# A change to a kernel

A Trainium2 kernel in raw Bass. Each change is traced through the code before it is run; then its result is given, and at the end why.

## The inputs

From the reference program:

~~~python
D_MODEL = 1024
BATCH = 1
SEQ = 1024
DEPTH = 1
D_MIX = D_MODEL
ATTN_HEADS = 8
ATTN_KV_HEADS = 2
ATTN_HEAD_DIM = 64
ATTN_GROUP = ATTN_HEADS // ATTN_KV_HEADS
WINDOW = 128
BLOCK = 128
N_BUCKETS = 32
MAX_DISTANCE = 128
GDN_HEADS = 4
GDN_HEAD_DIM = 128
CONV_K = 5
CHUNK = 64
N_DIR = 2
D_FF = 4 * D_MODEL
EPS = 1e-6
ATTN_Q = ATTN_HEADS * ATTN_HEAD_DIM
ATTN_KV = ATTN_KV_HEADS * ATTN_HEAD_DIM
GDN_W = GDN_HEADS * GDN_HEAD_DIM
D_IN = ATTN_Q + 2 * ATTN_KV + 4 * GDN_W + 2 * N_DIR * GDN_HEADS
SPLIT_POINTS = (ATTN_Q,
                ATTN_Q + ATTN_KV,
                ATTN_Q + 2 * ATTN_KV,
                ATTN_Q + 2 * ATTN_KV + 3 * GDN_W,
                ATTN_Q + 2 * ATTN_KV + 4 * GDN_W,
                ATTN_Q + 2 * ATTN_KV + 4 * GDN_W + N_DIR * GDN_HEADS)
FOX_HEADS = 8
FOX_HEAD_DIM = 64
FOX_WIDTH = FOX_HEADS * FOX_HEAD_DIM
DIFF_HEADS = 4
DIFF_QK_DIM = 64
DIFF_V_DIM = 2 * DIFF_QK_DIM
DIFF_WIDTH = DIFF_HEADS * DIFF_V_DIM
N_BRANCHES = 2
def setup_inputs(seed=0):
    out = dict(first_inputs(seed))
    for name, value in second_inputs(seed + 1).items():
        if name != "x":
            out[name + "_2"] = value
    return out
def setup_inputs(seed=0):
    import zlib
    import numpy as np
    out = dict(_drawn_inputs(seed))
    spreads = {}
    factors = {'norm_mix_w': 3.206,
     'attn_sink': 64.0,
     'gdn_norm_w': 5.08,
     'norm_ffn_w': 7.595,
     'lambda_q1_2': 64.0,
     'lambda_k1_2': 5.27,
     'lambda_q2_2': 36.08,
     'lambda_k2_2': 27.096}
    for name, (base, spread) in spreads.items():
        noise = np.random.default_rng([zlib.crc32(name.encode()), seed]).standard_normal(out[name].shape)
        drawn = base * np.exp(spread * noise) if base else spread * noise
        out[name] = __import__('jax').numpy.asarray(drawn.astype(out[name].dtype))
    for name, factor in factors.items():
        out[name] = (out[name] * factor).astype(out[name].dtype)
    return out
~~~

## The kernel

This version passes the check below. Parts that the changes do not touch are left out, as marked.

~~~python
import math
from contextlib import ExitStack
import numpy as np
import concourse.bass as bass
from concourse import mybir
ACT = mybir.ActivationFunctionType
ALU = mybir.AluOpType
F32 = mybir.dt.float32
F32R = mybir.dt.float32r
BF16 = mybir.dt.bfloat16
AX_X = mybir.AxisListType.X
P = 128
S, D = 1024, 1024
NT = S // P
KT = D // P
H8, HD = 8, 64
GH, GD = 4, 128
# ... lines 18 to 25 left out
BLK = 16
# ... lines 27 to 29 left out
(N_ATT, N_CONV, N_Z, N_AB, N_OUT1, N_FFN, N_FOX, N_FGT, N_ZA, N_GA, N_QB, N_VB, N_ZB, N_GB, N_BR, N_OUT2, N_END) = (
    0, 6, 18, 22, 23, 31, 95, 107, 108, 112, 122, 130, 134, 138, 144, 152, 160)
# ... lines 32 to 39 left out
V_MIX, V_FFN, V_FIN, V_PRE, V_POST, V_GDN, V_SUB, V_CONV = 0, 8, 16, 24, 32, 40, 41, 42
V_ROWS = V_CONV + 12 * CONV
# ... lines 42 to 77 left out
def build(nc, a, out):
    ctx = ExitStack()
    with ctx:
        used = []
        def sb(name, shape, dt, at):
            size = int(np.prod(shape[1:])) * (2 if dt == BF16 else 4)
            assert at * 1024 + size <= 212832, name
            used.append(name)
            return nc.alloc_sbuf_tensor_at(name, list(shape), dt, offset=16512 + int(at * 1024))
# ... lines 87 to 92 left out
        def late_sem(name, taken=[0]):
            taken[0] += 1
            return spent[taken[0] - 1]
        def dram(name, shape):
            return nc.dram_tensor(name, list(shape), F32, kind="Internal").ap()
        hT = sb("hT", [P, KT, S], F32, 0)
# ... lines 99 to 110 left out
        pv = sb("pv", [P, V_ROWS], F32, K0 + 3)
# ... lines 112 to 115 left out
        diagb = sb("diagb", [P, P], BF16, K0 + 4.5)
        identb = sb("identb", [P, P], BF16, K0 + 4.75)
# ... lines 118 to 125 left out
        R = 128
# ... lines 127 to 132 left out
        PS = ctx.enter_context(nc.psum_tensor("PS", [P, 8, 512], F32))
        def pair(s):
            return PS[:, 2 * s:2 * s + 2, :].rearrange("p b n -> p (b n)")
# ... lines 136 to 139 left out
        ps_free = sem("ps_free")
        bar = sem("phase_done")
# ... lines 142 to 152 left out
        def load_tile(sp, n, slot, src):
            if not (isinstance(n, int) and n < 2):
                sp.wait_ge(w_ready, n - 1)
            dst = Wraw[:, slot, :, 0:src.shape[-1]]
# ... lines 157 to 159 left out
        def load_group(sp, n0, count, w, c0, loop=True):
# ... lines 161 to 172 left out
        def load_range(sp, n0, n1):
            for first, count, name, c0, r0 in stream:
                lo, hi = max(n0, first), min(n1, first + count)
                w = a[name][r0:r0 + D, :]
                if hi - lo > 2:
                    even = (hi - lo) // 2 * 2
                    load_group(sp, lo, even, w, c0 + (lo - first) * P)
                    lo += even
                if hi > lo:
                    load_group(sp, lo, hi - lo, w, c0 + (lo - first) * P, loop=False)
# ... lines 183 to 234 left out
        def fill_quota(step, part, steps, tiles):
            at = [(2 * step + part + i) * 48 * tiles // (2 * steps) for i in range(2)]
            return at[1] - at[0]
        def fill_halves(step, steps, tiles):
            lo, hi = step * 48 * tiles // steps, (step + 1) * 48 * tiles // steps
# ... lines 240 to 333 left out
        def pe_phase0(pe):
# ... lines 335 to 349 left out
            spread_rows(pe, pair(3)).then_inc(ms_done, 1)
        def act_phase0(act):
            for half in range(2):
# ... lines 353 to 358 left out
                if half:
                    act.wait_ge(eps_ok, 1)
                    act.activation(ss[:, 0:NT], ss[:, 0:NT], ACT.Sqrt, scale=1.0 / D, bias=eps[:, 0:1]).then_inc(root_done, 1)
                for g in BY_ACT:
                    if g // KT == half:
                        act.wait_ge(xT_done, g + 1)
                        act.activation(hT[:, g % KT, half * 512:half * 512 + 512], PS[:, g % 4], ACT.Copy).then_inc(xT_act, 1)
        def dve_phase0(dve):
# ... lines 367 to 371 left out
            for g in BY_DVE:
                half, k = g // KT, g % KT
                dve.wait_ge(xT_done, g + 1)
                dve.tensor_copy(hT[:, k, half * 512:half * 512 + 512], PS[:, g % 4]).then_inc(xT_dve, 1)
# ... lines 376 to 395 left out
        oh_in, relb_ok, line_ps, line_sb, line_out, bias_in = [mixer_sem(x) for x in (
            "oh_in", "relb_ok", "line_ps", "line_sb", "line_out", "bias_in")]
        att_out = [mixer_sem("att_out0"), mixer_sem("att_out1")]
# ... lines 399 to 403 left out
        def band(n):
            lo, hi = max(n - 1, 0), min(n + 2, NT)
# ... lines 406 to 414 left out
        def sp_phase1(sp):
            sp.dma_start(onehot[:], a["consts"][0:33, C_OH:C_OH + 512]).then_inc(oh_in, 16)
            sp.dma_start(relb[0:32, :], a["rel_bias"]).then_inc(oh_in, 16)
            sp.dma_start(x_scr, hT[:]).then_inc(spill, 16)
# ... lines 419 to 427 left out
            sp.wait_ge(x_ready, KT)
            sp.dma_start(bias[:], bass.AP(line_scr.tensor, 127, [[H8 * 512 - 1, P], [512, H8], [1, 3 * P]])).then_inc(bias_in, 16)
            load_group(sp, N_CONV, 16, a["w_in"], QKV0)
            load_tile(sp, N_AB, N_AB % 2, cols(a["w_in"], AB0, 16)).then_inc(w_in[N_AB % 2], 16)
        def pool_phase1(pool):
# ... lines 433 to 443 left out
            pool.wait_ge(x_ready, KT)
# ... lines 445 to 454 left out
        def pe_phase1(pe):
# ... lines 456 to 460 left out
            pe.wait_ge(ps_free, 6)
# ... lines 462 to 470 left out
            def scores(u):
                n, h = divmod(u, H8)
                lo, hi, _, _ = band(n)
# ... lines 474 to 476 left out
                pe.matmul(PS[:, 2 + u % 2, 0:(hi - lo) * P], attT[rows_, h % 4, n * P:(n + 1) * P],
                          attT[rows_, 4, lo * P:hi * P], start=True, stop=True).then_inc(w_s, 1)
            def turn(u):
                lo, hi, _, _ = band(u // H8)
# ... lines 481 to 486 left out
            def values(u):
                n, h = divmod(u, H8)
                lo, hi, _, _ = band(n)
# ... lines 490 to 525 left out
        def act_phase1(act):
            split_act(act, 0)
            act.wait_ge(spill, 16)
            for j in range(6):
                act.wait_ge(mm_done, j + 1)
                act.activation(attT[:, j], pair(j % 2), ACT.Copy, scale=-0.125 if j < 4 else 1.0).then_inc(ps_free, 1)
                if j == 1:
                    act.wait_ge(line_ps, 1)
                    act.activation(line[:], PS[0:H8, 4, :], ACT.Copy).then_inc(line_sb, 1)
# ... lines 535 to 538 left out
            def evict(m):
# ... lines 540 to 550 left out
                act.activation(cpad[f % 2][rows_, 2 + 512 * b:514 + 512 * b], PS[rows_, b, :],
                               ACT.Silu if 12 <= f < 16 else ACT.Copy).then_inc(ps_free if b else half_free, 1)
                if b and f >= 12:
                    act.wait_ge(half_free, f + 1)
                    act.wait_ge(ps_free, n + 1)
                    if f < 16:
                        act.dma_start(z_scr[f - 12], cpad[f % 2][:, 2:S + 2]).then_inc(z_out[f % 2], 16)
                    else:
                        act.sem_inc(ab_sb, 1)
            def exps(u):
                lo, hi, _, _ = band(u // H8)
                act.wait_ge(w_red, u + 1)
                act.activation(wS[:, u % 2, 0:(hi - lo) * P], wS[:, u % 2, 0:(hi - lo) * P], ACT.Exp,
                               bias=negm[:, u:u + 1], scale=-1.0, accum_out=sums[:, u:u + 1]).then_inc(w_exp, 1)
            def copy_out(n):
# ... lines 566 to 568 left out
                act.activation(aO[:, n % 2], PS[:, 7], ACT.Copy).then_inc(w_out, 1)
# ... lines 570 to 592 left out
        def dve_phase1(dve):
# ... lines 594 to 599 left out
            def conv(f, tap):
                w = pv[:, V_CONV + 12 * tap + f:V_CONV + 12 * tap + f + 1]
                x = cpad[f % 2][:, tap:tap + S]
                if tap == 0:
                    dve.wait_ge(ps_free, N_CONV + f + 1)
                    dve.wait_ge(half_free, f + 1)
                    dve.tensor_scalar(Craw[:, f], x, w, None, ALU.mult)
                else:
                    dve.drain()
                    ins = dve.scalar_tensor_tensor(Craw[:, f], x, w, Craw[:, f], ALU.mult, ALU.add)
                    if tap == CONV - 1:
                        ins.then_inc(conv_done, 1)
            def maxes(u):
                n, h = divmod(u, H8)
                lo, hi, c0, c1 = band(n)
# ... lines 615 to 620 left out
            def copies(u):
                lo, hi, _, _ = band(u // H8)
# ... lines 623 to 700 left out
        def sp_phase3(sp):
# ... lines 702 to 704 left out
            for scr in (wy_scr, wt_scr):
                sp.dma_start(bass.AP(scr.tensor, 0, [[4 * GH * MAT // P, P], [1, 4 * GH * MAT // P]]),
                             oacc[:].rearrange("p t c -> p (t c)")[:, 0:4 * GH * MAT // P]).then_inc(zeros_out, 16)
# ... lines 708 to 710 left out
            for p in range(NT // 2):
                for d in range(2):
                    for e in range(2):
                        t = 2 * p + e if d == 0 else NT - 1 - 2 * p - e
                        m = (2 * d + e) * GH * NB
                        sp.dma_start(blk_beta[m:m + GH * NB, p], bass.AP(
                            beta_scr.tensor, (8 * t + 4 * d) * P, [[BLK, GH * NB], [1, BLK]])).then_inc(beta_in, 16)
# ... lines 718 to 753 left out
        def act_phase3(act):
# ... lines 755 to 764 left out
            act.activation(betaT[:], PS[0:NT * 8, 7, 384:512], ACT.Copy).then_inc(g_eg, 1)
            for t in range(NT + 1):
                if t < NT:
# ... lines 768 to 772 left out
                    act.activation(Craw[:, 8:12, t * P:(t + 1) * P], heads(PS[:, b + 2]), ACT.Copy).then_inc(t_v, 1)
                    act.wait_ge(t_ss, t + 1)
                    act.activation(nrm[:, t], nrm[:, t], ACT.Sqrt, bias=eps[:, 0:1]).then_inc(t_root, 1)
                if t >= 1:
                    act.wait_ge(t_back, t)
                    act.activation(Craw[:, 4:8, (t - 1) * P:t * P], heads(PS[:, 6]), ACT.Copy).then_inc(t_kT, 1)
# ... lines 779 to 809 left out
        kg, _ = units("kg", 96)
        dec, _ = units("dec", 104)
        gl, _ = units("gl", 112)
        kd, _ = units("kd", R + 64)
# ... lines 814 to 819 left out
        def two(x):
            return [mixer_sem(f"{x}_{d}") for d in range(2)]
# ... lines 822 to 1023 left out
        def act_phase4(act):
# ... lines 1025 to 1034 left out
            for p in range(NP2):
                for n in range(NL):
                    for e, d in four:
                        act.wait_ge(d_ut[d], 2 * (NL * p + n) + e + 1)
                        act.activation(U_of(p, e, d), heads(bank(d, 2 + e)), ACT.Copy).then_inc(d_u[d], 1)
                for e, d in four:
                    act.wait_ge(d_wt[d], 2 * p + e + 1)
                    act.activation(wTn[e][d], heads(bank(d, 2 + e)), ACT.Copy, scale=-1.0).then_inc(d_wtn[d], 1)
                for e, d in four:
                    act.wait_ge(d_v[d], 2 * p + e + 1)
                    act.activation(W_of(p, e, d), heads(bank(d, 0)), ACT.Copy).then_inc(d_vn[d], 1)
                if p + 2 < NP2:
                    decays(p + 2)
        def dve_phase4(dve):
# ... lines 1049 to 1058 left out
            def solve(p):
# ... lines 1060 to 1064 left out
                for d in range(2):
                    m = slice(d * half, (d + 1) * half)
                    g = blkG[m].rearrange("p j i -> p i j") if d == 0 else blkG[m]
                    ins = dve.scalar_tensor_tensor(blkA[m], g, -1.0, blk_beta[m, p].unsqueeze(2).to_broadcast([half, BLK, BLK]),
                                                   ALU.mult, ALU.mult)
                ins.then_inc(blk_scaled, 1)
# ... lines 1071 to 1085 left out
            def levels(p, solving):
                dve.drain()
                for n in range(LV0, LEVELS):
# ... lines 1089 to 1097 left out
                    for e, d in four:
                        dve.wait_ge(d_wx[d], i + e + 1)
                        w = W_of(p, e, d).rearrange("p h (b two c) -> p h b two c", two=2, c=1 << n)[:, :, :, d, :]
                        dve.tensor_tensor(w, w, bank(d, e)[:, 0:256].rearrange(
                            "p (h b c) -> p h b c", **shape), ALU.subtract).then_inc(d_w[d], 1)
# ... lines 1103 to 1131 left out
        on = sb("on", [P, 2, 512], F32, 23)
# ... lines 1133 to 1149 left out
        def act_phase5(act):
            for t in range(NT):
# ... lines 1152 to 1157 left out
                act.activation(XBh[:, :, t * P:(t + 1) * P], heads(yg[:, t % 2]), ACT.Copy).then_inc(p_hi, 1)
# ... lines 1159 to 1164 left out
        def dve_phase5(dve):
            dve.wait_ge(z_back, 16)
            def scale(t):
# ... lines 1168 to 1188 left out
        def sp_phase6(sp):
            sp.dma_start(hT[:], x_scr).then_inc(x_back, 16)
# ... lines 1191 to 1197 left out
        def dve_phase6(dve):
            dve.wait_ge(x_back, 16)
            for j in range(8):
                n = N_OUT1 + j
                dve.wait_ge(mm_done, n + 1)
                dve.tensor_tensor(hT[:, j], hT[:, j], pair(n % 2), ALU.add).then_inc(ps_free, 1)
# ... lines 1204 to 1206 left out
        def act_phase6(act):
            for j in range(8):
                act.wait_ge(ps_free, N_OUT1 + j + 1)
                if j >= 3:
                    act.wait_ge(sq_used, j - 2)
                act.activation(acc[:] if j == 0 else sq[:, j % 2], hT[:, j], ACT.Square).then_inc(sq_done, 1)
# ... lines 1213 to 1215 left out
        f_sq, f_hi, f_ready = late_sem("ffn_squared"), late_sem("ffn_hi"), late_sem("ffn_ready")
# ... lines 1217 to 1220 left out
        def pe_phase7(pe):
# ... lines 1222 to 1224 left out
            spread_rows(pe, pair(3)).then_inc(ms_done, 1)
            hidden = [(k, Fh[:, k], Fl[:, k]) for k in range(8)]
            def second(q):
                pe.wait_ge(f_ready, q * 8 + 7)
                pe.sem_inc(f_taken, 1)
# ... lines 1230 to 1247 left out
        def act_phase7(act):
            act.wait_ge(col_done, 1)
            act.activation(sp2[:, 0:8], PS[:, 4, 0:8], ACT.Sqrt, scale=1.0 / D, bias=eps[:, 0:1]).then_inc(root_done, 1)
            split_act(act, 8)
            def first(q):
                for j in range(8):
                    act.wait_ge(mm_done, q * 16 + (N_FFN + j + 1))
                    act.wait_ge(f_read, q * 8 + (j + 1))
                    if j == 0:
                        act.wait_ge(ps_free, q * 16 + N_FFN)
                    act.activation(rbuf[:], pair((N_FFN + j) % 2), ACT.Relu).then_inc(ps_free, 1)
                    act.wait_ge(f_sq, q * 8 + (j + 1))
                    act.activation(Fh[:, j], rbuf[:], ACT.Copy).then_inc(f_hi, 1)
# ... lines 1261 to 1263 left out
            for j in range(8):
                act.wait_ge(ps_free, N_FOX - 8 + j + 1)
                if j >= 3:
                    act.wait_ge(sq_used, 7 + j - 2)
                act.activation(facc[0][:] if j == 0 else fsq[0][:, j % 2], hT[:, j], ACT.Square)
                act.activation(facc[1][:] if j == 0 else fsq[1][:, j % 2], hT[:, j], ACT.Square,
                               scale=pv[:, V_FIN + j:V_FIN + j + 1]).then_inc(sq_done, 1)
        f_read = late_sem("ffn_buffer_free")
        f_taken = late_sem("ffn_quarter_taken")
        def dve_phase7(dve):
# ... lines 1274 to 1277 left out
            dve.tensor_tensor(sp2[:, 32:40], pv[:, V_FIN:V_FIN + KT], pv[:, V_PRE:V_PRE + KT], ALU.mult)
            dve.wait_ge(ms_done, 2)
            split_dve(dve, 8, pv[:, V_FFN:V_FFN + KT], pair(3))
            dve.sem_inc(f_read, 1)
            def first(q):
                for j in range(8):
                    dve.wait_ge(ps_free, q * 16 + (N_FFN + j + 1))
                    dve.tensor_tensor(rbuf[:], rbuf[:], rbuf[:], ALU.mult).then_inc(f_sq, 1)
                    dve.wait_ge(f_hi, q * 8 + (j + 1))
                    dve.tensor_tensor(Fl[:, j], rbuf[:], Fh[:, j].bitcast(F32), ALU.subtract).then_inc(f_ready, 1)
                    dve.wait_ge(f_ready, q * 8 + (j + 1))
                    dve.sem_inc(f_read, 1)
            with dve.Fori(0, 3) as q:
                first(q)
                for j in range(8):
                    dve.wait_ge(mm_done, q * 16 + (N_FFN + 8 + j + 1))
                    dve.tensor_tensor(hT[:, j], hT[:, j], pair((N_FFN + j) % 2), ALU.add).then_inc(ps_free, 1)
                dve.drain()
            first(3)
            for j in range(8):
                dve.wait_ge(mm_done, N_FOX - 8 + j + 1)
                dve.tensor_tensor(hT[:, j], hT[:, j], pair((N_FFN + j) % 2), ALU.add).then_inc(ps_free, 1)
                if j:
                    dve.wait_ge(sq_done, 8 + j + 1)
                    for i in range(2):
# ... lines 1303 to 1309 stand in the diff
            load_range(sp, N_FOX + 2, N_FOX + 8)
            sp.wait_ge(h_final, 1)
            sp.dma_start(x_scr, hT[:]).then_inc(spill, 16)
            load_range(sp, N_FOX + 8, N_ZA + 2)
        def pool_phase9(pool):
            split(pool, N_FOX + 2, N_ZA + 2)
        h_final, m2_done = late_sem("h_final"), late_sem("second_norm_sum")
        dg1 = sb("dg1", [P, S], F32, R + 72)
        def pe_phase9(pe):
# ... lines 1319 to 1325 left out
            product_two(pe, N_FOX, model, lambda k: pe.wait_ge(x_ready, 16 + k + 1))
# ... lines 1327 to 1330 left out
            pairs(pe, N_FOX + 2, 10, lambda n, j, slot: product(pe, n, slot, model))
            product(pe, N_FGT, N_FGT % 2, model)
        def act_phase9(act):
            act.wait_ge(col_done, 2)
            act.activation(sp2[:, 8:16], PS[:, 4, 0:8], ACT.Sqrt, scale=1.0 / D, bias=eps[:, 0:1]).then_inc(root_done, 1)
            act.wait_ge(m2_done, 1)
            act.activation(sp2[:, 16:24], sp2[:, 16:24], ACT.Sqrt, scale=1.0 / D, bias=eps[:, 0:1]).then_inc(root_done, 1)
            split_act(act, 16)
# ... lines 1339 to 1347 stand in the diff
        def dve_phase9(dve):
            r1, m2, r12 = sp2[:, 8:16], sp2[:, 16:24], sp2[:, 24:32]
            dve.wait_ge(root_done, 3)
            dve.reciprocal(r1, r1)
# ... lines 1352 to 1361 left out
            dve.tensor_tensor(facc[0][:].rearrange("p (t c) -> p t c", c=P), spread, r12.unsqueeze(2).to_broadcast([P, NT, P]),
                              ALU.mult).then_inc(acc_done, 1)
            dve.tensor_tensor(dg1[:].rearrange("p (t c) -> p t c", c=P), spread, r1.unsqueeze(2).to_broadcast([P, NT, P]),
                              ALU.mult).then_inc(acc_done, 1)
# ... lines 1366 to 1374 stand in the diff
        sel = sb("sel", [H8, H8 * P], F32, R + 48)
        diagf = sb("diagf", [P, P], F32, R + 52)
        sel_in = late_sem("sel_in")
        v_t, v_c, l_x, l_ln, l_ones = [late_sem(x) for x in ("vals_turned", "vals_copied", "lf_x", "lf_ln", "lf_ones")]
# ... lines 1379 to 1384 stand in the diff
                if t >= 2:
                    pe.wait_ge(v_c, base + t - 1)
                for j in range(4):
                    mm = pe.transpose(PS[:, t % 2, j * P:(j + 1) * P], vT[:, j, t * P:(t + 1) * P], ident[:])
                mm.then_inc(v_t, 1)
        def copy_values(act, base):
            for t in range(NT):
                act.wait_ge(v_t, base + t + 1)
                act.activation(vtok[:, t], PS[:, t % 2], ACT.Copy).then_inc(v_c, 1)
        def pe_phase10(pe):
            turn_values(pe, VaT, 0)
        def act_phase10(act):
# ... lines 1397 to 1399 left out
            act.activation(lf[:, 1], lf[:, 1], ACT.Exp, scale=-1.0)
# ... lines 1401 to 1403 left out
        def dve_phase10(dve):
            dve.tensor_scalar(lf[:, 0], fT[:], bfg[:, 0:1], None, ALU.add).then_inc(l_x, 1)
            dve.memset(lf[:, 2], 1.0)
            dve.tensor_copy(identb[:], ident[:])
            dve.wait_ge(sel_in, 32)
            dve.tensor_copy(diagb[:], diagf[:])
# ... lines 1410 to 1412 left out
            dve.tensor_tensor(lf[:, 1], lf[:, 0], lf[:, 1], ALU.subtract)
# ... lines 1414 to 1420 left out
        f_s, f_red, f_exp, f_t, f_pt, f_pv, f_cb, f_cbc, f_norm = [late_sem("fox_" + x) for x in (
            "scores", "max", "exp", "pT", "pT_copied", "pv", "c_spread", "c_copied", "normed")]
        gate_out = [late_sem("gate_out0"), late_sem("gate_out1")]
        UF = H8 * NT
        def pieces(i):
            return [(c, min(4, i + 1 - 4 * c)) for c in range(i // 4 + 1)]
        first_piece = [0]
        for u in range(UF):
            first_piece.append(first_piece[-1] + len(pieces(u % NT)))
        FOX_STEPS = first_piece[-1]
# ... lines 1431 to 1437 stand in the diff
            fill = fill_product(pe, FOX_FILL, F_FOX)
            def fill_in(step, part):
                for _ in range(fill_quota(step, part, FOX_STEPS, len(FOX_FILL))):
                    next(fill)
            def spread(h, half, p):
                if p:
                    pe.wait_ge(f_pt, p)
                if half or h:
                    pe.wait_ge(f_cbc, 2 * h + half)
                pe.matmul(PS[:, 6], sel[:, h * P:(h + 1) * P], cum[:, half * 512:(half + 1) * 512],
# ... lines 1448 to 1462 stand in the diff
                    pe.wait_ge(f_exp, u + 1)
                if p >= 1:
                    pe.wait_ge(f_pt, p)
                pe.wait_ge(f_cbc, spreads)
# ... lines 1467 to 1470 left out
            def values(u, c, w):
# ... lines 1472 to 1476 left out
                for b in range(w):
                    k = 4 * c + b
                    mm = pe.matmul(PS[:, 7, i * HD:(i + 1) * HD], aPT[:, p % 2, b * P:(b + 1) * P],
                                   vtok[:, k, h * HD:(h + 1) * HD], start=(k == 0), stop=(k == i))
# ... lines 1481 to 1485 left out
            for u in range(UF):
                h, i = divmod(u, NT)
                for c, w in pieces(i):
# ... lines 1489 to 1501 left out
        def act_phase11(act):
            def spread_copy(h, half):
# ... lines 1504 to 1506 left out
                act.activation(cB[:, h % 2, half * 512:(half + 1) * 512], PS[:, 6], ACT.Copy).then_inc(f_cbc, 1)
# ... lines 1508 to 1515 left out
            for u in range(UF):
                h, i = divmod(u, NT)
                for c, w in pieces(i):
# ... lines 1519 to 1523 left out
                    for m in fill_halves(p, FOX_STEPS, len(FOX_FILL)):
                        fill_evict(act, N_ZA, F_FOX, m, gbuf, lambda j: z_scr[j] if j < 4 else gate_scr[j - 4], gate_out, 0)
            for s in range(2):
                act.wait_ge(gate_out[s], 8 * len(FOX_FILL))
        def dve_phase11(dve):
            def maxes(u):
                h, i = divmod(u, NT)
                w = (i + 1) * P
                dve.wait_ge(f_s, u + 1)
# ... lines 1533 to 1536 left out
                dve.tensor_tensor_reduce(aS[:, u % 2, 0:w], pair(1 + u % 2)[:, 0:w], cB[:, h % 2, 0:w], 1.0, BIG,
# ... lines 1538 to 1544 left out
            def norm(h):
                us = slice(h * NT, h * NT + NT)
# ... lines 1547 to 1550 left out
                dve.tensor_tensor(otok[:, :, h * HD:(h + 1) * HD], PS[:, 7].rearrange("p (i c) -> p i c", c=HD),
                                  bc(rden[:, us], HD), ALU.mult).then_inc(f_norm, 1)
            maxes(0)
            for u in range(UF):
                h, i = divmod(u, NT)
                for c, w in pieces(i):
                    if c == 0 and u + 1 < UF:
                        maxes(u + 1)
                    if i == 1 and h:
                        norm(h - 1)
# ... lines 1561 to 1568 stand in the diff
        zt = sb("zt", [P, 4, S], F32, 0)
        xt = sb("xt", [P, 2, S], F32, 24)
        rot = sb("rot", [P, P], F32, R + 76)
        rope_in, za_in = late_sem("rope_in"), late_sem("za_in")
        o_t, o_z, o_y = late_sem("out_turned"), late_sem("out_silu"), late_sem("out_gated")
        r_x, r_rot, r_done = late_sem("rope_x"), late_sem("rope_turned"), late_sem("rope_done")
        def sp_phase12(sp):
            c = a["consts"]
            sp.dma_start(zt[:], z_scr.rearrange("j p t -> p j t")).then_inc(za_in, 16)
            for dst, c0, w in ((cosT, C_COS, S), (sinT, C_SIN, S), (rot, C_ROT, P)):
                sp.dma_start(dst[:], c[:, c0:c0 + w]).then_inc(rope_in, 16)
            load_range(sp, N_QB + 2, N_ZB + 2)
        def pool_phase12(pool):
            split(pool, N_QB + 2, N_ZB + 2)
        def turn_tile(pe, src, j, count):
            if count >= 2:
                pe.wait_ge(o_y, count - 1)
# ... lines 1586 to 1589 left out
        def pe_phase12(pe):
            turn_tile(pe, otok, 0, 0)
            turn_tile(pe, otok, 1, 1)
            product(pe, N_QB, N_QB % 2, model)
# ... lines 1594 to 1596 left out
            for j in range(1, 9):
                if j < 8:
                    product(pe, N_QB + j, (N_QB + j) % 2, model)
                g = j - 1
                pe.wait_ge(r_x, g + 1)
                if g < 2:
                    pe.wait_ge(o_y, 4)
                else:
                    pe.wait_ge(r_done, g - 1)
                for b in range(2):
                    mm = pe.matmul(PS[:, 4 + 2 * (g % 2) + b], rot[:], xt[:, g % 2, b * 512:(b + 1) * 512],
                                   start=True, stop=True)
# ... lines 1609 to 1614 stand in the diff
                if g >= 2:
                    act.wait_ge(r_done, g - 1)
# ... lines 1617 to 1626 stand in the diff
                dve.wait_ge(o_t, j + 1)
# ... lines 1628 to 1645 stand in the diff
        def act_phase13(act):
            act.wait_ge(lam_dot, 1)
            act.activation(lam[:, 2:4], lam[:, 0:2], ACT.Exp).then_inc(lam_exp, 1)
            copy_values(act, NT)
        def dve_phase13(dve):
# ... lines 1651 to 1656 left out
            dve.sem_inc(lam_dot, 1)
            dve.wait_ge(lam_exp, 1)
            dve.tensor_tensor(lam[:, 4:5], lam[:, 3:4], lam[:, 2:3], ALU.subtract)
# ... lines 1660 to 1663 left out
        bO = sb("bO", [P, NT, 512], F32, 16)
        b_s, b_red, b_exp, b_pd, b_t, b_pt, b_pv, b_norm = [late_sem("diff_" + x) for x in (
            "scores", "max", "exp", "combined", "pT", "pT_copied", "pv", "normed")]
        UD = GH * NT
# ... lines 1668 to 1674 stand in the diff
            fill = fill_product(pe, DIFF_FILL, F_DIFF)
            def fill_in(step, part):
                for _ in range(fill_quota(step, part, DIFF_STEPS, len(DIFF_FILL))):
# ... lines 1678 to 1692 stand in the diff
                    pe.wait_ge(b_pd, u + 1)
                if p >= 1:
                    pe.wait_ge(b_pt, p)
                for b in range(w):
# ... lines 1697 to 1712 left out
            for u in range(UD):
                for c, w in pieces(u % NT):
# ... lines 1715 to 1724 left out
        def act_phase14(act):
            def exps(u):
                w = (u % NT + 1) * P
                for m in range(2):
# ... lines 1729 to 1731 left out
                    elif u >= 2:
                        act.wait_ge(b_pd, u - 1)
                    act.activation(bP[m][:, u % 2, 0:w], pair(1 + m)[:, 0:w], ACT.Exp,
                                   bias=negm[:, 2 * u + m:2 * u + m + 1], scale=-1.0,
                                   accum_out=sums[:, 2 * u + m:2 * u + m + 1]).then_inc(b_exp, 1)
            exps(0)
            for u in range(UD):
                for c, w in pieces(u % NT):
# ... lines 1740 to 1742 left out
                    for m in fill_halves(p, DIFF_STEPS, len(DIFF_FILL)):
                        fill_evict(act, N_ZB, F_DIFF, m, gbuf,
                                   lambda j: z_scr[j] if j < 4 else gate_scr[GATES_A + j - 4], gate_out, len(FOX_FILL))
            for s in range(2):
                act.wait_ge(gate_out[s], 8 * (len(FOX_FILL) + len(DIFF_FILL)))
        def dve_phase14(dve):
            def maxes(u):
                w = (u % NT + 1) * P
                for m in range(2):
                    dve.wait_ge(b_s, 2 * u + m + 1)
                    dve.tensor_reduce(negm[:, 2 * u + m:2 * u + m + 1], pair(1 + m)[:, 0:w], AX_X, ALU.min
# ... lines 1754 to 1777 left out
            for u in range(UD):
                pcs = pieces(u % NT)
# ... lines 1780 to 1786 left out
                        combine(u + 1)
            norm(UD // 4 - 1)
        Yb = sb("Yb", [P, 4, S], F32, R + 16)
        bsq = sb("bsq", [P, 2, 512], F32, R + 56)
        zb_in = late_sem("zb_in")
# ... lines 1792 to 1797 stand in the diff
                turn_tile(pe, bO, j, 4 + j)
        def act_phase15(act):
            for t in range(NT):
                if t >= 2:
                    act.wait_ge(s_ss, t - 1)
                act.activation(bsq[:, t % 2], bO[:, t], ACT.Square).then_inc(s_sq, 1)
            act.wait_ge(s_ss, NT)
            act.activation(ss[:, 0:32], ss[:, 0:32], ACT.Sqrt, scale=1.0 / GD, bias=eps[:, 1:2]).then_inc(s_root, 1)
        def dve_phase15(dve):
# ... lines 1807 to 1816 left out
            for j in range(4):
                dve.wait_ge(o_t, 4 + j + 1)
                dve.scalar_tensor_tensor(Yb[:, j], pair(2 + j % 2), pv[:, V_SUB:V_SUB + 1], zt[:, j],
                                         ALU.mult, ALU.mult).then_inc(o_y, 1)
        y_hi = late_sem("y_hi")
        def ysrc(k):
            return (Ya if k < 4 else Yb)[:, k % 4]
        def act_phase16(act):
            for k in range(KT):
                act.activation(xh(k), ysrc(k), ACT.Copy).then_inc(y_hi, 1)
        def dve_phase16(dve):
            for k in range(KT):
                dve.wait_ge(y_hi, k + 1)
                dve.tensor_tensor(xl(k), ysrc(k), xh(k).bitcast(F32), ALU.subtract)
# ... lines 1831 to 1833 left out
        gate_in = [late_sem("gate_in0"), late_sem("gate_in1")]
        m_done, m_sum, m_hi, m_lo = [late_sem("merge_" + x) for x in ("products", "sum", "hi", "lo")]
        def sp_phase17(sp):
            load_range(sp, N_BR + 2, N_OUT2 + 2)
        def pool_phase17(pool):
            split(pool, N_BR + 2, N_OUT2 + 2)
        def pe_phase17(pe):
            for j in range(8):
                n, slot = N_BR + j, (N_BR + j) % 2
                pe.wait_ge(w_ready, n + 1)
                if j < 2:
                    pe.wait_ge(ps_free, N_BR)
# ... lines 1846 to 1856 left out
        def act_phase17(act):
# ... lines 1858 to 1860 left out
            for j in range(8):
                act.wait_ge(m_sum, j + 1)
                act.activation(Mh[:, j], m1[:], ACT.Copy).then_inc(m_hi, 1)
                if j + 2 < 8:
                    act.dma_start(gin[:, j % 2], view[j + 2]).then_inc(gate_in[j % 2], 16)
        def dve_phase17(dve):
            for j in range(8):
                dve.wait_ge(gate_in[j % 2], 16 * (j // 2 + 1))
                dve.wait_ge(mm_done, N_BR + j + 1)
                dve.tensor_tensor(m1[:], gin[:, j % 2, 0], pair(2 * (j % 2)), ALU.mult)
                dve.tensor_tensor(m2[:], gin[:, j % 2, 1], pair(2 * (j % 2) + 1), ALU.mult).then_inc(m_done, 1)
# ... lines 1872 to 1874 left out
                dve.tensor_tensor(Ml[:, j], m1[:], Mh[:, j].bitcast(F32), ALU.subtract).then_inc(m_lo, 1)
                dve.drain()
            dve.sem_inc(ps_free, 8)
# ... lines 1878 to 1885 left out
        h_in = [late_sem("residual_in0"), late_sem("residual_in1")]
        y_scaled, y_sq, y_used, y_turned, y_tok, h_tok, y_col, y_root, y_rec, y_normed, y_dve, y_pool, y_out = [late_sem("last_" + x) for x in (
# ... lines 1888 to 1923 left out
        def act_phase18(act):
# ... lines 1925 to 1934 left out
            for j in range(8):
                n = N_OUT2 + j
                act.wait_ge(mm_done, n + 1)
                act.activation(yT[:, j % 2], pair(n % 2), ACT.Copy, scale=pv[:, V_POST + j:V_POST + j + 1]).then_inc(y_scaled, 1)
                if j >= 3:
                    act.wait_ge(y_used, j - 2)
                act.activation(yacc[:] if j == 0 else ysq[:, j % 2], pair(n % 2), ACT.Square).then_inc(y_sq, 1)
                act.wait_ge(y_scaled, j + 1)
                act.wait_ge(y_sq, j + 1)
                act.sem_inc(ps_free, 1)
# ... lines 1945 to 1948 left out
            act.activation(rpost[:], PS[:, 0, 0:NT], ACT.Sqrt, scale=1.0 / D, bias=eps[:, 0:1]).then_inc(y_root, 1)
            act.wait_ge(y_rec, 1)
            act.wait_ge(y_tok, 8)
            for t in BY_POOL:
                act.activation(ytok[:, t], ytok[:, t], ACT.Copy, scale=rpost[:, t:t + 1]).then_inc(y_normed, 1)
        def dve_phase18(dve):
            def tokens(j):
                dve.wait_ge(y_turned, j + 1)
                dve.tensor_copy(htok[:, :, j * P:(j + 1) * P], pair(3).rearrange("p (t c) -> p t c", c=P)).then_inc(h_tok, 1)
# ... lines 1958 to 1974 left out
        def run(eng, phases):
            for k, phase in enumerate(phases):
                phase(eng)
                barrier(eng, k)
        block = ctx.enter_context(nc.Block())
        @block.sync
        def _(sp):
# ... lines 1982 to 1985 left out
        def _(pool):
# ... lines 1987 to 1990 left out
        def _(pe):
# ... lines 1992 to 1995 left out
        def _(act):
# ... lines 1997 to 2000 left out
        def _(dve):
# ... lines 2002 to 2029 left out
~~~

## The check

Each version is built for the chip and then run in the instruction-level simulator with its race detector on. The run must end, and the outputs must be finite and agree with the reference within bounds. A version can fail by a data race, a semaphore race, a deadlock, NaN or inf, wrong values, a read of memory that it has not written, or a refusal by the build. The simulator fills memory that was never written with NaN and refuses most reads of bytes that still belong to an earlier tile. The race detector takes semaphore waits and drains, with what follows from them, as order. Queue order serves between TensorE's matmuls and transposes, except in the row-tile case below; on another engine it does not order a compute instruction's write after an earlier compute instruction's read, whatever the distance. It also counts as data races, when nothing orders them, two engines on one PSUM bank and 32-partition quadrant, reads included; two matmuls from different row tiles of one tiling mode into one bank and quadrant; and two Pool instructions in which different Q7 cores both read or both write the same 16 partitions, the cores being counted from each operand's start partition. A wait on an engine's compute instruction covers its earlier compute instructions. Most reads of SBUF or PSUM bytes last written under another tensor's name are refused, padding included.

## Change 1, to the kernel above

~~~diff
--- before.py
+++ after.py
@@ -1303,7 +1303,29 @@
                         ins = dve.tensor_tensor(facc[i][:], facc[i][:], fsq[i][:, j % 2], ALU.add)
                     ins.then_inc(sq_used, 1)
                     dve.drain()
-        Qa, Ka = sb("Qa", [P, 4, S], F32, R), sb("Ka", [P, 4, S], F32, R + 16)
+        st_h, st_l = sb("st_h", [P, 2, S], F32R, R + 48), sb("st_l", [P, 2, S], F32R, R + 56)
+        qs_scr, ks_scr = dram("qs_scr", [2, 4, P, S]), dram("ks_scr", [2, 4, P, S])
+        qk_hi, qk_lo = late_sem("qk_hi"), late_sem("qk_lo")
+        qk_out, qk_in = [[late_sem(f"qk_{x}{i}") for i in range(2)] for x in ("out", "in")]
+        def store_halves(eng, j, hi, lo, out_sem):
+            scr = qs_scr if j < 4 else ks_scr
+            eng.dma_start(scr[0, j % 4], hi.bitcast(F32)).then_inc(out_sem, 16)
+            eng.dma_start(scr[1, j % 4], lo.bitcast(F32)).then_inc(out_sem, 16)
+        def load_map(eng, g, bufs, in_sem):
+            at = g * HD * S
+            q, kh, kl = bufs
+            eng.dma_start(q[:].bitcast(F32), bass.AP(qs_scr.tensor, at, [[4 * P * S, 2], [S, HD], [1, S]])).then_inc(in_sem, 16)
+            eng.dma_start(kh[:].bitcast(F32), bass.AP(ks_scr.tensor, at, [[0, 2], [S, HD], [1, S]])).then_inc(in_sem, 16)
+            eng.dma_start(kl[:].bitcast(F32), bass.AP(ks_scr.tensor, at + 4 * P * S, [[0, 2], [S, HD], [1, S]])).then_inc(in_sem, 16)
+        def map_bufs(name, at):
+            return [sb(f"{name}_{x}", [P, S], F32R, at + 4 * i) for i, x in enumerate(("q", "kh", "kl"))]
+        def map_scores(pe, bufs, i, dst):
+            q, kh, kl = bufs
+            for c, w in pieces(i):
+                for x in (kh, kl):
+                    mm = pe.matmul(dst(c)[:, 0:w * P], q[:, i * P:(i + 1) * P], x[:, c * 512:c * 512 + w * P],
+                                   start=(x is kh), stop=(x is kl and c != i // 4))
+            return pe.matmul(dst(c)[:, (w - 1) * P:w * P], identb[:], diagb[:], start=False, stop=True)
         VaT = sb("VaT", [P, 4, S], F32, R + 32)
         fT = sb("fT", [H8, S], F32, R + 72)
         def sp_phase9(sp):
@@ -1339,9 +1361,17 @@
             for j in range(13):
                 n = N_FOX + j
                 act.wait_ge(mm_done, n + 1)
-                if j < 12:
-                    act.activation((Qa, Ka, VaT)[j // 4][:, j % 4], pair(n % 2), ACT.Copy, scale=-0.125 if j < 4 else 1.0
-                                   ).then_inc(ps_free, 1)
+                if j < 8:
+                    if j >= 2:
+                        act.wait_ge(qk_out[j % 2], 32 * (j // 2))
+                    act.activation(st_h[:, j % 2], pair(n % 2), ACT.Copy, scale=-0.125 if j < 4 else 1.0).then_inc(qk_hi, 1)
+                    act.wait_ge(qk_hi, j + 1)
+                    act.wait_ge(qk_lo, j + 1)
+                    store_halves(act, j, st_h[:, j % 2], st_l[:, j % 2], qk_out[j % 2])
+                elif j < 12:
+                    if j == 8:
+                        act.wait_ge(ps_free, N_FOX + 8)
+                    act.activation(VaT[:, j % 4], pair(n % 2), ACT.Copy).then_inc(ps_free, 1)
                 else:
                     act.activation(fT[:], pair(n % 2)[0:H8, :], ACT.Copy).then_inc(ps_free, 1)
             act.wait_ge(spill, 32)
@@ -1366,9 +1396,19 @@
             dve.wait_ge(ms_done, 3)
             split_dve(dve, 16, sp2[:, 32:40], pair(3))
             dve.wait_ge(ms_done, 4)
-            for k in range(KT):
-                ins = dve.scalar_tensor_tensor(hT[:, k], hT[:, k], pv[:, V_FIN + k:V_FIN + k + 1], pair(2), ALU.mult, ALU.mult)
-            ins.then_inc(h_final, 1)
+            for j in range(8):
+                dve.wait_ge(qk_hi, j + 1)
+                dve.scalar_tensor_tensor(st_l[:, j % 2], pair((N_FOX + j) % 2), -0.125 if j < 4 else 1.0,
+                                         st_h[:, j % 2].bitcast(F32), ALU.mult, ALU.subtract).then_inc(qk_lo, 1)
+                dve.wait_ge(qk_lo, j + 1)
+                dve.sem_inc(ps_free, 1)
+                for k in (2 * j, 2 * j + 1):
+                    if k < KT:
+                        ins = dve.scalar_tensor_tensor(hT[:, k], hT[:, k], pv[:, V_FIN + k:V_FIN + k + 1], pair(2),
+                                                       ALU.mult, ALU.mult)
+                if j == 3:
+                    ins.then_inc(h_final, 1)
+        fox_bufs = [map_bufs("fox0", R), map_bufs("fox1", R + 12)]
         vtok = sb("vtok", [P, NT, 512], F32, 0)
         cum = sb("cum", [H8, S], F32, 16)
         lf = sb("lf", [H8, 3, S], F32, 20)
@@ -1379,6 +1419,10 @@
         def sp_phase10(sp):
             sp.dma_start(sel[:], a["consts"][0:H8, C_SEL:C_SEL + H8 * P]).then_inc(sel_in, 16)
             sp.dma_start(diagf[:], a["consts"][:, C_DIAG:C_DIAG + P]).then_inc(sel_in, 16)
+            for i in range(2):
+                sp.wait_ge(qk_out[i], 128)
+            for h in range(2):
+                load_map(sp, h, fox_bufs[h], qk_in[h])
             sp.wait_ge(sel_in, 32)
         def turn_values(pe, vT, base):
             for t in range(NT):
@@ -1431,7 +1475,14 @@
         FOX_FILL = list(range(N_ZA, N_QB))
         F_FOX, F_DIFF = len(BAND_FILL), len(BAND_FILL) + len(FOX_FILL)
         def sp_phase11(sp):
-            load_range(sp, N_ZA + 2, N_QB + 2)
+            todo = [((i - 1) * FOX_STEPS / len(FOX_FILL), "tile", N_ZA + 2 + i) for i in range(len(FOX_FILL))]
+            todo += [(FOX_STEPS * (h - 1) / H8, "head", h) for h in range(2, H8)]
+            for _, what, x in sorted(todo):
+                if what == "tile":
+                    load_range(sp, x, x + 1)
+                else:
+                    sp.wait_ge(f_s, NT * (x - 1))
+                    load_map(sp, x, fox_bufs[x % 2], qk_in[x % 2])
         def pool_phase11(pool):
             split(pool, N_ZA + 2, N_QB + 2)
         def pe_phase11(pe):
@@ -1448,15 +1499,11 @@
                           start=True, stop=True).then_inc(f_cb, 1)
             def scores(u):
                 h, i = divmod(u, NT)
-                r = slice(HD * (h % 2), HD * (h % 2) + HD)
+                if i == 0:
+                    pe.wait_ge(qk_in[h % 2], 48 * (h // 2 + 1))
                 if u >= 2:
                     pe.wait_ge(f_red, u - 1)
-                for c, w in pieces(i):
-                    last = c == i // 4
-                    mm = pe.matmul(PS[:, 2 + 2 * (u % 2) + c, 0:w * P], Qa[r, h // 2, i * P:(i + 1) * P],
-                                   Ka[r, h // 2, c * 512:c * 512 + w * P], start=True, stop=not last)
-                mm = pe.matmul(PS[:, 2 + 2 * (u % 2) + c, (w - 1) * P:w * P], identb[:], diagb[:], start=False, stop=True)
-                mm.then_inc(f_s, 1)
+                map_scores(pe, fox_bufs[h % 2], i, lambda c: PS[:, 2 + 2 * (u % 2) + c]).then_inc(f_s, 1)
             def turn(u, c, w, spreads):
                 p = first_piece[u] + c
                 if c == 0:
@@ -1561,8 +1608,11 @@
                     copies(u, c, w)
             norm(H8 - 1)
         Ya = sb("Ya", [P, 4, S], F32, R)
-        Qb = sb("Qb", [P, 4, S], F32, R + 16)
-        Kb = sb("Kb", [P, 4, S], F32, R + 32)
+        rr = sb("rr", [P, 2, S], F32, R + 16)
+        rt_h, rt_l = sb("rt_h", [P, 2, S], F32R, R + 24), sb("rt_l", [P, 2, S], F32R, R + 32)
+        ya_scr = dram("ya_scr", [P, 4, S])
+        rq_hi, rq_lo, ya_out, ya_in = [late_sem(x) for x in ("rope_hi", "rope_lo", "ya_out", "ya_in")]
+        rq_out, rq_in = [[late_sem(f"rope_{x}{i}") for i in range(2)] for x in ("out", "in")]
         VbT = sb("VbT", [P, 4, S], F32, R + 48)
         cosT, sinT = sb("cosT", [P, S], F32, R + 64), sb("sinT", [P, S], F32, R + 68)
         rt1 = sb("rt1", [P, S], F32, R + 72)
@@ -1609,6 +1659,14 @@
                 mm.then_inc(r_rot, 1)
             each(N_VB, 4, lambda n, j, slot: product(pe, n, slot, model))
         def act_phase12(act):
+            def high(g):
+                act.wait_ge(r_done, g + 1)
+                if g >= 2:
+                    act.wait_ge(rq_out[g % 2], 32 * (g // 2))
+                act.activation(rt_h[:, g % 2], rr[:, g % 2], ACT.Copy).then_inc(rq_hi, 1)
+                act.wait_ge(rq_hi, g + 1)
+                act.wait_ge(rq_lo, g + 1)
+                store_halves(act, g, rt_h[:, g % 2], rt_l[:, g % 2], rq_out[g % 2])
             for g in range(8):
                 n = N_QB + g
                 act.wait_ge(mm_done, n + 1)
@@ -1617,10 +1675,19 @@
                 act.activation(xt[:, g % 2], pair(n % 2), ACT.Copy, scale=-0.125 if g < 4 else 1.0).then_inc(ps_free, 1)
                 act.wait_ge(ps_free, n + 1)
                 act.sem_inc(r_x, 1)
+                if g:
+                    high(g - 1)
+                if g == 4:
+                    act.wait_ge(o_y, 4)
+                    act.dma_start(ya_scr, Ya[:]).then_inc(ya_out, 16)
+            high(7)
             for j in range(4):
                 n = N_VB + j
                 act.wait_ge(mm_done, n + 1)
                 act.activation(VbT[:, j], pair(n % 2), ACT.Copy).then_inc(ps_free, 1)
+            act.wait_ge(ya_out, 16)
+            for i in range(2):
+                act.wait_ge(rq_out[i], 128)
         def dve_phase12(dve):
             dve.wait_ge(za_in, 16)
             for j in range(4):
@@ -1628,18 +1695,26 @@
                 dve.tensor_tensor(Ya[:, j], zt[:, j], pair(2 + j % 2), ALU.mult).then_inc(o_y, 1)
             dve.wait_ge(rope_in, 48)
             for g in range(8):
-                dst = (Qb if g < 4 else Kb)[:, g % 4]
+                dst = rr[:, g % 2]
                 dve.wait_ge(r_rot, g + 1)
                 dve.tensor_tensor(rt1[:], pair(2 + g % 2), sinT[:], ALU.mult)
                 dve.tensor_tensor(dst, xt[:, g % 2], cosT[:], ALU.mult)
                 dve.drain()
                 dve.tensor_tensor(dst, dst, rt1[:], ALU.add).then_inc(r_done, 1)
+                dve.wait_ge(rq_hi, g + 1)
+                dve.tensor_tensor(rt_l[:, g % 2], dst, rt_h[:, g % 2].bitcast(F32), ALU.subtract).then_inc(rq_lo, 1)
                 dve.drain()
         lrow = sb("lrow", [P, 4, HD], F32, 16)
+        diff_bufs = [[map_bufs(f"diff{i}{m}", R + 24 * i + 12 * m) for m in range(2)] for i in range(2)]
+        def load_head(sp, h):
+            for m in range(2):
+                load_map(sp, 2 * h + m, diff_bufs[h % 2][m], rq_in[h % 2])
         lam_in, lam_dot, lam_exp = late_sem("lam_in"), late_sem("lam_dot"), late_sem("lam_exp")
         def sp_phase13(sp):
             for i, name in enumerate(("lambda_q1_2", "lambda_k1_2", "lambda_q2_2", "lambda_k2_2")):
                 sp.dma_start(lrow[:, i], a[name].partition_broadcast(P)).then_inc(lam_in, 16)
+            for h in range(2):
+                load_head(sp, h)
             sp.wait_ge(lam_in, 64)
         def pe_phase13(pe):
             turn_values(pe, VbT, NT)
@@ -1668,7 +1743,14 @@
         DIFF_STEPS = first_piece[UD]
         DIFF_FILL = list(range(N_ZB, N_BR))
         def sp_phase14(sp):
-            load_range(sp, N_ZB + 2, N_BR + 2)
+            todo = [((i - 1) * DIFF_STEPS / len(DIFF_FILL), "tile", N_ZB + 2 + i) for i in range(len(DIFF_FILL))]
+            todo += [(DIFF_STEPS * (h - 1) / GH, "head", h) for h in range(2, GH)]
+            for _, what, x in sorted(todo):
+                if what == "tile":
+                    load_range(sp, x, x + 1)
+                else:
+                    sp.wait_ge(b_s, 2 * NT * (x - 1))
+                    load_head(sp, x)
         def pool_phase14(pool):
             split(pool, N_ZB + 2, N_BR + 2)
         def pe_phase14(pe):
@@ -1678,15 +1760,12 @@
                     next(fill)
             def scores(u):
                 h, i = divmod(u, NT)
+                if i == 0:
+                    pe.wait_ge(rq_in[h % 2], 96 * (h // 2 + 1))
                 for m in range(2):
-                    r = slice(HD * m, HD * m + HD)
                     if u >= 1:
                         pe.wait_ge(b_exp, 2 * (u - 1) + m + 1)
-                    for c, w in pieces(i):
-                        mm = pe.matmul(PS[:, 2 + 2 * m + c, 0:w * P], Qb[r, h, i * P:(i + 1) * P],
-                                       Kb[r, h, c * 512:c * 512 + w * P], start=True, stop=(c != i // 4))
-                    mm = pe.matmul(PS[:, 2 + 2 * m + c, (w - 1) * P:w * P], identb[:], diagb[:], start=False, stop=True)
-                    mm.then_inc(b_s, 1)
+                    map_scores(pe, diff_bufs[h % 2][m], i, lambda c: PS[:, 2 + 2 * m + c]).then_inc(b_s, 1)
             def turn(u, c, w):
                 p = first_piece[u] + c
                 if c == 0:
@@ -1792,6 +1871,8 @@
         s_sq, s_ss, s_root, s_n = [late_sem("subln_" + x) for x in ("squared", "summed", "root", "normed")]
         def sp_phase15(sp):
             sp.dma_start(zt[:], z_scr.rearrange("j p t -> p j t")).then_inc(zb_in, 16)
+            sp.dma_start(Ya[:], ya_scr).then_inc(ya_in, 16)
+            sp.wait_ge(ya_in, 16)
         def pe_phase15(pe):
             pe.wait_ge(s_n, NT)
             for j in range(4):
~~~

### Trace

1. Hunks in order.
- Phase 7 to 9 boundary: `Qa`/`Ka` go. `st_h` (R+48..R+56) and `st_l` (R+56..R+64) arrive, with scratch `qs_scr`/`ks_scr`, semaphores `qk_hi`, `qk_lo`, `qk_out[2]`, `qk_in[2]`, and the helpers.
- `act_phase9`: j<8 evicts to `st_h` and stores by DMA; j=8..11 go to `VaT`.
- `dve_phase9`: low halves into `st_l`, `ps_free` from DVE, `hT` scaling interleaved.
- `fox_bufs` at R..R+24; `sp_phase10` loads two heads after the `sel`/`diagf` DMAs.
- `sp_phase11`: tiles interleaved with heads 2..7.
- Fox `scores`: `map_scores` on 128 rows.
- Phase 12: `rr`, `rt_h`, `rt_l` at R+16..R+40, the `ya_scr` spill, rope stores.
- `diff_bufs` at R..R+48, loaded in phases 13 and 14; diff `scores` changed; `Ya` reloaded in phase 15.

2. Phase 9, first trips. For j=0, ACT copies `pair(0)` (N_FOX is 95, so n%2 is 1 and the pair is in fact `pair(1)`; banks 2-3) to `st_h[:,0]` and raises `qk_hi` to 1. DVE waits for `qk_hi` 1 before reading the same banks, so the two engines do not meet there. DVE writes `st_l[:,0]`, `qk_lo` becomes 1, then `ps_free` rises after `dve.wait_ge(qk_lo, j + 1)`. ACT waits for both before `store_halves`. The operands are legal for Vector: one PSUM tensor, one SBUF tensor and an immediate.

3. Slot reuse inside phase 9. Is `st_l[:,0]` rewritten at j=2 while the j=0 store reads it? ACT waits `qk_out[0]` >= 32 before the j=2 copy, and DVE waits `qk_hi` 3, which follows. At j=6 ACT waits 96 (stores j=0,2,4); at j=7 it waits 96 on slot 1 (j=1,3,5). Closed within the loop. The j=6 and j=7 stores themselves still have no wait on them in this loop.

4. `ps_free` changes its incrementing engine at j=8. ACT first waits `ps_free` >= N_FOX+8, so all eight DVE increments precede its own. Closed.

5. `h_final`: k=2j,2j+1 for j=0..3 covers k=0..7; `ins` at j=3 is k=7. DVE needs `qk_hi` 4, thus product N_FOX+3. SP loads N_FOX+2..N_FOX+7 before waiting on `h_final`, so PE has its weights. `qk_out` for j=2 and 3 comes from ACT's own DMAs. No cycle.

6. Where do the j=6 and j=7 stores become ordered? After j=12, `act_phase9` ends with `act.wait_ge(spill, 32)`. `spill` belongs to SP's `x_scr` DMA, a different DMA issued after `h_final`. It says nothing about the stores of j=6 and j=7. The phase ends without `qk_out` >= 128.

7. `sp_phase10` issues, in order: `sp.dma_start(sel[:], ...)`, `sp.dma_start(diagf[:], ...)`, and only then `sp.wait_ge(qk_out[i], 128)`. Addresses: `sel` is [8,1024] fp32 at R+48, 4 KiB, partitions 0..7, R+48..R+52. `st_h` is [128,2,1024] at R+48, so slot 0 is exactly R+48..R+52 and slot 1 is R+52..R+56. `diagf` is 128 fp32 at R+52, 512 bytes on 128 partitions, inside slot 1.

8. So `sel` writes bytes that the j=6 high store reads, and `diagf` writes bytes that the j=7 high store reads. Could something else order them? The stores are on ACT's queue, the loads on SP's; the Trainium skill's DMA page says nothing orders DMAs except the completion semaphore, not queue or engine. The `barrier` body is left out. What is printed elsewhere is explicit: phase 11 and phase 14 end with `gate_out` waits, and the new phase 12 ends with `rq_out[i]` >= 128. ACT reaching the barrier shows only that the DMAs were issued, since their completion increments go to `qk_out`. The final 32 on each `qk_out` is first awaited by SP after both loads were issued.

9. Would elapsed time help? Products for j=8..12 run between, so bytes probably leave in time, but the detector counts semaphore waits and drains, not time. An ACT drain would not cover a DMA's semaphore either.

10. Remaining places. `sp_phase10` loads `fox_bufs` after `qk_out` 128 each (4 tiles × 32), so scratch is written before its read. `load_map` offset g·64·1024 picks rows of head g; q holds high and low halves, kh and kl are each doubled, so the product has all four terms.

11. Phase 11: head x overwrites `fox_bufs[x%2]` after `f_s` >= 8(x-1), which means heads up to x-2 are scored. PE waits 48·(h//2+1); the third-head load is issued only after PE has passed the earlier wait. Closed.

12. Phase 12: `rr[:, g%2]` at g=2 is rewritten after ACT's read at g=0; DVE had waited `rq_hi` 1, then its own low subtraction and `drain`. `high(g)` waits `rq_out` before reusing `rt_h`. `Ya` is stored after `o_y` 4, with `ya_out`, `rq_out` awaited by phase end. Phase 13 loads over R..R+48 are therefore ordered. This end-of-phase wait is exactly what phase 9 lacks.

13. Phase 14: `b_s` >= 16(h-1) frees head h-2; 96 per head matches six DMAs of 16. Phase 15 awaits `ya_in`. The size of `spent` behind `late_sem` is left out, and whether a DMA takes [2,64,1024] into [128,1024] is not settled by printed lines.

14. Weighing: one fault is found and it does not depend on schedule: the DMA writes of `sel` and `diagf` are unordered with the last two `st_h` store reads. It comes before any new head load. The forecast is a data race on SBUF at R+48..R+56; a builder refusal of an unseen kind is the lesser possibility.

Verdict before the run: it fails with a data race (chance of passing: 10 in 100).

### Result

The version failed with a data race.

~~~text
RaceCondition: Single-core race (core 0)
WRITE(sel_149) without proper synchronization with prior op READ(st_h_135) that updates att_out0 to 112, but this WRITE only waited on att_out0 >= 96 since its last clear or decrement (64 increments before that are not counted). Both are SDMA packets (numbered per (queue, engine) ring, over the whole run, in the order their producers registered them): prior is packets on HWDGE queue of Activation (qActDynamicHW) engines 0,1,2,3,4,5,6,7,8,9,10,11,12,13,14,15 (#24 on engine 0); current is packets on HWDGE queue of SP (qSPDynamicHW) engines 0,1,2,3,4,5,6,7 (#189 on engine 0): different DMA queues [cut]
Prior Instruction I-12461 : ACT DMACopy wait:S[bias_in]>=7 out=[dt.float32@ks_scr_set+262144:[[1024, 128], [1, 1024]]] in=[dt.float32@st_h_135_set:[[2048, 128], [1, 1024]]] queue=qActDynamicHW mode=Copy oob_is_err=True cce_op=AluOpType.bypass single_packet=False ant_dge_precooked=True  update:S[att_out0]+=16
Current Instruction I-749 :  SP DMACopy wait:S[phase_done]>=40 out=[dt.float32@sel_149_set:[[1024, 8], [1, 1024]]] in=[dt.float32@in_consts_set+4736:[[6272, 8], [1, 1024]]] queue=qSPDynamicHW mode=Copy oob_is_err=True cce_op=AluOpType.bypass single_packet=False ant_dge_precooked=True  update:S[band_exp]+=16
~~~

## Trying a fix

Steps 6 to 8 found this. The prior read is the j=6 high store: `ks_scr+262144` is tile 2, and it brings `att_out0`, here `qk_out[0]`, from 96 to 112. Only 96 had been awaited when `sel` was loaded. `diagf` meets slot 1 likewise; `act_phase9` must await 128 on both.

~~~diff
--- before.py
+++ after.py
@@ -1376,4 +1376,6 @@
                     act.activation(fT[:], pair(n % 2)[0:H8, :], ACT.Copy).then_inc(ps_free, 1)
             act.wait_ge(spill, 32)
+            for i in range(2):
+                act.wait_ge(qk_out[i], 128)
         def dve_phase9(dve):
             r1, m2, r12 = sp2[:, 8:16], sp2[:, 16:24], sp2[:, 24:32]
~~~

Four tiles with two stores of 16 make exactly 128 on each `qk_out`, so ACT can always pass the new waits. The barrier should carry ACT's wait for 128 to SP, before `sel` and `diagf` are written. No space or count changes. The remaining risk is a fault in phases 10 to 15 that the early stop hid; the waits recounted there close. Chance of passing: 82 in 100.

The patched version passed the check.

The run confirms that with 128 awaited on both `qk_out` semaphores the check is passed; the patched version was not run on a chip. The patch cures the fault. Since ACT now waits before the barrier, every engine that meets it there waits for the last stores. The `barrier` body is left out, so this rests on the pass. The waits need not stand in `act_phase9`: SP's own waits, put above the `sel` load in `sp_phase10`, would order both loads as well. With the patch, SP's waits of 128 after those loads are redundant.

## Why change 1 failed

The rule comes from the message and from the Trainium skill's DMA page: nothing but a wait orders a DMA on one queue after a DMA on another, and a wait for the full completion count shows that the first DMA's reads are finished. Before the change `st_h` did not exist, so no phase 9 store read these bytes.

A chip has the same hazard: a late store would send `sel` bytes to `ks_scr`.

The trace in hindsight. The forecast was right, and steps 6 to 8 decided it. The message confirms the `sel` pair; the `diagf` pair follows from the addresses and was not named. One slip: step 2's "copies `pair(0)`" should be `pair(1)`, which the same sentence corrects. Step 8's "not queue or engine" is too broad: within one ring a later packet's write does come after an earlier packet's read, but these DMAs are on different queues. Step 9's "probably leave in time" is a guess, and the `barrier` body in step 8 was left out. The patched version settles step 13's doubts: the semaphores suffice, and the [2,64,1024] source into [128,1024] is accepted. Its pass also agrees with the orders closed in steps 2 to 5 and 10 to 13. No second fault showed.

To carry over. When a later phase writes the addresses of a staging buffer that DMAs store from, check that the full completion count, the last stores included, is awaited before the first such write, by the engine that issues it, by one whose later increment it waits for, or ahead of a barrier that it passes (a later packet of the same ring needs no wait for this); waits made for slot reuse leave those last stores uncovered.
